# A change to a kernel

A Trainium2 kernel in Tile. Each change is traced through the code before it is run; then its result is given, and at the end why.

## The inputs

From the reference program:

~~~python
D_MODEL = 1024
BATCH = 1
SEQ = 2048
DEPTH = 1
LRU_HEADS = 16
LRU_HEAD_DIM = 64
D_LRU = LRU_HEADS * LRU_HEAD_DIM
SC_GROUPS = 8
SC_GROUP_DIM = 64
D_SC = SC_GROUPS * SC_GROUP_DIM
D_MIX = D_LRU + D_SC
D_IN = 2 * D_LRU + 3 * D_SC
LRU_CONV_WIDTH = 4
SC_CONV_WIDTH = 3
RG_C = 8.0
D_FF = 3 * D_MODEL
FFN_CONV_WIDTH = 3
EPS = 1e-6
kernel_name = "hymba_style_rglru_shortconv_convffn"
_drawn_inputs = setup_inputs
def setup_inputs(seed: int = 0) -> dict:
    key = jax.random.key(seed)
    ks = jax.random.split(key, 20)
    f32 = jnp.float32
    res_scale = (2.0 * DEPTH) ** -0.5
    x = jax.random.normal(ks[0], (BATCH, SEQ, D_MODEL), f32)
    norm1_g = 1.0 + 0.02 * jax.random.normal(ks[1], (DEPTH, D_MODEL), f32)
    w_in = jax.random.normal(ks[2], (DEPTH, D_MODEL, D_IN), f32) * D_MODEL ** -0.5
    lru_conv_w = jax.random.normal(ks[3], (DEPTH, LRU_CONV_WIDTH, D_LRU), f32) * LRU_CONV_WIDTH ** -0.5
    lru_conv_b = 0.02 * jax.random.normal(ks[4], (DEPTH, D_LRU), f32)
    lru_wa = jax.random.normal(ks[5], (DEPTH, LRU_HEADS, LRU_HEAD_DIM, LRU_HEAD_DIM), f32) * LRU_HEAD_DIM ** -0.5
    lru_ba = 0.02 * jax.random.normal(ks[6], (DEPTH, D_LRU), f32)
    lru_wx = jax.random.normal(ks[7], (DEPTH, LRU_HEADS, LRU_HEAD_DIM, LRU_HEAD_DIM), f32) * LRU_HEAD_DIM ** -0.5
    lru_bx = 0.02 * jax.random.normal(ks[8], (DEPTH, D_LRU), f32)
    u = jax.random.uniform(ks[9], (DEPTH, D_LRU), f32, minval=0.9, maxval=0.999)
    a0 = u ** (1.0 / RG_C)
    lru_lambda = jnp.log(a0) - jnp.log1p(-a0)
    sc_conv_w = jax.random.normal(ks[10], (DEPTH, SC_CONV_WIDTH, D_SC), f32) * SC_CONV_WIDTH ** -0.5
    w_out = jax.random.normal(ks[11], (DEPTH, D_MIX, D_MODEL), f32) * D_MIX ** -0.5 * res_scale
    norm2_g = 1.0 + 0.02 * jax.random.normal(ks[12], (DEPTH, D_MODEL), f32)
    w_up = jax.random.normal(ks[13], (DEPTH, D_MODEL, 2 * D_FF), f32) * D_MODEL ** -0.5
    ffn_conv_w = jax.random.normal(ks[14], (DEPTH, FFN_CONV_WIDTH, 2 * D_FF), f32) * FFN_CONV_WIDTH ** -0.5
    w_down = jax.random.normal(ks[15], (DEPTH, D_FF, D_MODEL), f32) * D_FF ** -0.5 * res_scale
    final_g = 1.0 + 0.02 * jax.random.normal(ks[16], (D_MODEL,), f32)
    return {"x": x, "norm1_g": norm1_g, "w_in": w_in, "lru_conv_w": lru_conv_w,
            "lru_conv_b": lru_conv_b, "lru_wa": lru_wa, "lru_ba": lru_ba, "lru_wx": lru_wx,
            "lru_bx": lru_bx, "lru_lambda": lru_lambda, "sc_conv_w": sc_conv_w, "w_out": w_out,
            "norm2_g": norm2_g, "w_up": w_up, "ffn_conv_w": ffn_conv_w, "w_down": w_down,
            "final_g": final_g}
def setup_inputs(seed=0):
    import zlib
    import numpy as np
    out = dict(_drawn_inputs(seed))
    spreads = {}
    factors = {'norm1_g': 3.493,
     'lru_ba': 55.859,
     'lru_bx': 57.883,
     'norm2_g': 17.363,
     'final_g': 8.176,
     'lru_conv_b': 5.713}
    for name, (base, spread) in spreads.items():
        noise = np.random.default_rng([zlib.crc32(name.encode()), seed]).standard_normal(out[name].shape)
        drawn = base * np.exp(spread * noise) if base else spread * noise
        out[name] = __import__('jax').numpy.asarray(drawn.astype(out[name].dtype))
    for name, factor in factors.items():
        out[name] = (out[name] * factor).astype(out[name].dtype)
    return out
~~~

## The kernel

This version passes the check below. Parts that the changes do not touch are left out, as marked.

~~~python
from contextlib import ExitStack
import concourse.bass as bass
import concourse.tile as tile
from concourse import mybir
from concourse._compat import with_exitstack
F32 = mybir.dt.float32
F32R = mybir.dt.float32r
AF = mybir.ActivationFunctionType
ALU = mybir.AluOpType
P = 128
D = 1024
S = 2048
KC = D // P
T = 1024
NB = 512
NH = S // T
NLRU = 8
NSC = 4
NFF = 24
UNITS = [(u[0], int(u[1])) for u in "L0 L1 S0 L2 L3 S1 L4 L5 S2 L6 L7 S3".split()]
EPS = 1e-6
HP = 120
HW = 90
WARM = 11
NOUT = NLRU + NSC
NI = NFF // 2
W_OPS = ["W21", "W11", "W22", "W12"]
S_OPS = ["S1", "S2", "S3", "S4"]
F_OPS = ["B11", "B21", "B22", "T1", "T2", "T3", "T4"]
SWEEPS = [
    ("W11", "B11", True),
    ("S1", "T1", False),
    ("S2", "T2", True),
    ("W12", "B21", False),
    ("S3", "T3", True),
    ("S4", "B22", False),
    ("W22", "T4", True),
]
TAKEN = [
# ... lines 40 to 47 left out
PLACE = {"11": (0, 0), "12": (0, 1), "21": (1, 0), "22": (1, 1)}
O_G1, O_G2, O_GF = 0, 8, 16
O_LCW = 24
O_LCB = O_LCW + 32
O_BA = O_LCB + 8
O_BX = O_BA + 8
O_LAM = O_BX + 8
O_SCW = O_LAM + 8
O_FCW = O_SCW + 12
NPAR = O_FCW + 144
# ... lines 58 to 69 left out
):
    nc = tc.nc
    ctx.enter_context(tc.manual_schedule(engines={mybir.EngineType.PE, mybir.EngineType.SP}))
    cp = ctx.enter_context(tc.tile_pool(name="cp", bufs=1))
    sb = ctx.enter_context(tc.tile_pool(name="sb", bufs=1))
    ub = ctx.enter_context(tc.tile_pool(name="ub", bufs=1))
    dr = ctx.enter_context(tc.tile_pool(name="dr", bufs=1, space=bass.MemoryType.DRAM))
    pp = ctx.enter_context(tc.tile_pool(name="pp", bufs=8, space=bass.MemoryType.PSUM))
    prm = cp.tile([P, NPAR], F32, name="prm")
    nc.sync.dma_start(prm, par)
    ones = cp.tile([P, P], F32, name="ones")
    nc.gpsimd.memset(ones, 1.0 / D)
    ones_r = cp.tile([P, P], F32R, name="ones_r")
    nc.scalar.activation(ones_r, ones, AF.Copy)
    eps = cp.tile([P, 1], F32, name="eps")
    nc.gpsimd.memset(eps, EPS)
    c8 = cp.tile([P, NLRU], F32, name="c8")
    nc8 = cp.tile([P, NLRU], F32, name="nc8")
    xl_halo = cp.tile([P, NLRU, 3], F32, name="xl_halo")
    h_last = cp.tile([P, NLRU], F32, name="h_last")
    p_halo = cp.tile([P, NSC, 2], F32, name="p_halo")
    u_halo = cp.tile([P, 2 * NFF, 2], F32, name="u_halo")
    y_d = [[dr.tile([P, T], F32, name=f"y_d{h}_{k}") for k in range(NOUT)] for h in range(NH)]
    f_d = [{o: [dr.tile([P, 2, NB], F32, name=f"f_d{h}_{o}_{k}") for k in range(NI // 2)] for o in F_OPS} for h in range(NH)]
    s_d = {o: [dr.tile([P, 2, NB], F32, name=f"s_d{o}_{k}") for k in range(NI // 2)] for o in S_OPS}
    x2_d = [[dr.tile([2, P, T], F32, name=f"x2_d{h}_{m}") for m in range(KC // 2)] for h in range(NH)]
    x3_d = [dr.tile([2, P, T], F32, name=f"x3_d{m}") for m in range(KC // 2)]
    def col(o):
        return prm[:, o : o + 1]
    def page(name, tag, bufs):
        return sb.tile([P, 2, NB], F32, name=name, tag=tag, bufs=bufs)
    def act(name):
        return page(name, "act", 28)
    def wpage(name):
        return page(name, "w", 10)
    def tmp(name):
        return page(name, "tmp", 7)
    def big(name, side):
        return ub.tile([P, T + 3], F32, name=name, tag="ab"[side], bufs=2)
    def raw_tile(name):
        return sb.tile([P, 6, NB], F32, name=name, tag="wr", bufs=2)
    def pst(name):
        return pp.tile([P, NB], F32, name=name, tag="ps")
    def pst2(name):
        return [pst(f"{name}_b{b}") for b in range(T // NB)]
    def flat(t):
        return t.rearrange("p a b -> p (a b)")
    def r32(ap):
        return ap.bitcast(F32R)
    def blk(b):
        return slice(b * NB, (b + 1) * NB)
    def decay_rates():
        z = cp.tile([P, NLRU], F32, name="dz")
        t = cp.tile([P, NLRU], F32, name="dt")
        e = cp.tile([P, NLRU], F32, name="de")
        s2 = cp.tile([P, NLRU], F32, name="ds2")
# ... lines 126 to 133 left out
        for _ in range(3):
# ... lines 135 to 146 left out
        nc.vector.tensor_scalar(nc8, t, -8.0, None, ALU.mult)
    waiting = []
    def defer(n, dst, src):
        waiting.append([n, dst, src])
    def tick():
        for w in waiting:
            w[0] -= 1
        while waiting and waiting[0][0] <= 0:
            _, dst, src = waiting.pop(0)
            nc.sync.dma_start(dst, src)
    def split(hi, lo, src):
        nc.scalar.activation(r32(hi), src, AF.Copy)
        nc.vector.tensor_tensor(r32(lo), src, hi, ALU.subtract)
    def mm3(ps, w, x, first, last):
        (whi, wlo), (xhi, xlo) = w, x
        for i, (a, b) in enumerate(((whi, xhi), (whi, xlo), (wlo, xhi))):
            nc.tensor.matmul(ps, r32(a), r32(b), start=(first and i == 0), stop=(last and i == 2))
    gate_raw = {}
    def load_parts(src, name, parts, gate=None):
        tile_ = raw_tile(f"wr_{name}")
        raw = flat(tile_)
        hi = flat(wpage(f"wh_{name}"))
        lo = flat(wpage(f"wl_{name}"))
        n = T // parts
        for i in range(parts):
            ks = slice(i * n, (i + 1) * n)
            nc.sync.dma_start(raw[:, ks], src[:, ks])
            with tc.high_priority(offset=HW):
                split(hi[:, ks], lo[:, ks], raw[:, ks])
            if gate is not None and i == 0:
                gate_raw[gate] = tile_[:, 4, : 2 * P]
                nc.sync.dma_start(gate_raw[gate], w_gate[gate])
            yield hi, lo
    def load_weights(src, name, gate=None):
        out = next(load_parts(src, name, 1, gate))
        tick()
        return out
    def wcol(hl, k):
        s = slice(k * P, (k + 1) * P)
        return hl[0][:, s], hl[1][:, s]
    def product_step(ps, w, x, first, last):
        (whi, wlo), (xhi, xlo) = w, x
        for i, (a, b) in enumerate(((whi, xhi), (whi, xlo), (wlo, xhi))):
            for t in range(T // NB):
                nc.tensor.matmul(
                    ps[t], r32(a), r32(b[:, blk(t)]), start=(first and i == 0), stop=(last and i == 2)
                )
    def product(ps, wts, acts):
        n = len(acts)
        for k in range(n):
            product_step(ps, wcol(wts, k), acts[k], k == 0, k == n - 1)
    def add_square(acc, src, first, name, eng):
        if first:
            nc.scalar.activation(acc, src, AF.Square)
        else:
            sq = flat(tmp(f"sq_{name}"))[:, : src.shape[-1]]
            nc.scalar.activation(sq, src, AF.Square)
            eng.tensor_tensor(acc, acc, sq, ALU.add)
    def mean_split(acc, name):
        n = acc.shape[-1]
        hi = flat(tmp(f"rh_{name}"))[:, :n]
        lo = flat(tmp(f"rl_{name}"))[:, :n]
        with tc.high_priority(offset=HP):
            split(hi, lo, acc)
        return hi, lo
    def inv_rms(acc, name, parts=None):
        n = acc.shape[-1]
        terms = parts or mean_split(acc, name)
        pss = [pst(f"ms_{name}_{t}") for t in range(0, n, NB)]
        for i, x in enumerate(terms):
            for b, p in enumerate(pss):
                nc.tensor.matmul(p, ones_r, r32(x[:, blk(b)]), start=i == 0, stop=i == len(terms) - 1)
        with tc.high_priority(offset=HP):
            y = flat(tmp(f"ry_{name}"))[:, :n]
            for b, p in enumerate(pss):
                nc.scalar.activation(y[:, blk(b)], p, AF.Abs_reciprocal_sqrt, bias=eps)
                nc.vector.scalar_tensor_tensor(acc[:, blk(b)], p, EPS, y[:, blk(b)], ALU.add, ALU.mult)
            nc.vector.scalar_tensor_tensor(acc, acc, -0.5, y, ALU.mult, ALU.mult)
            nc.vector.scalar_tensor_tensor(acc, acc, 1.5, y, ALU.add, ALU.mult)
        return acc
    def with_halo(name, n, half, store, side):
        t = big(name, side)
        if half == 0:
            nc.gpsimd.memset(t[:, 0:n], 0.0)
        else:
            nc.gpsimd.tensor_copy(t[:, 0:n], store)
        return t
    def keep_halo(t, n, half, store):
        if half < NH - 1:
            nc.gpsimd.tensor_copy(store, t[:, T : T + n])
    def conv(dst, src, taps, o_w, bias=None):
        last = taps - 1
        if bias is None:
# ... lines 240 to 244 left out
    def lru_conv(c, half, ps, rs):
        xl = with_halo(f"xl{half}_{c}", 3, half, xl_halo[:, c, :], c % 2)
        evac(xl[:, 3 : 3 + T], ps, rs)
        keep_halo(xl, 3, half, xl_halo[:, c, :])
        cv = flat(act(f"cv{half}_{c}"))
        conv(cv, xl, 4, O_LCW + 4 * c, bias=col(O_LCB + c))
        xc = (flat(act(f"xch{half}_{c}")), flat(act(f"xcl{half}_{c}")))
        split(xc[0], xc[1], cv)
        return xc, cv
    def lru_gate(c, half, ps, rs):
        g = flat(act(f"g{half}_{c}"))
        evac(g, ps, rs)
        return g
    def gate_weights(c, half):
        raw = gate_raw[c]
        gw = flat(act(f"gw{half}_{c}"))
        hi, lo = gw[:, 0 : 2 * P], gw[:, 2 * P : 4 * P]
        with tc.high_priority(offset=HW):
            split(hi, lo, raw)
        return hi, lo
    def lru_gates(c, half, xc, gw):
        pss = []
        for g, name in enumerate("ri"):
            ps = pst2(f"z{name}{half}_{c}")
            product_step(ps, wcol(gw, g), xc, True, True)
            pss.append(ps)
        return pss
# ... lines 272 to 274 left out
        with tc.high_priority(offset=HP):
# ... lines 276 to 294 left out
    def in_product(o, half, acts):
        ps = pst2(f"zin{half}_{o}")
        product(ps, load_weights(w_in[o], f"in{half}_{o}", o - NLRU if NLRU <= o < 2 * NLRU else None), acts)
        return ps
    def evac(dst, ps, rs):
        with tc.high_priority(offset=HP):
            for b, p in enumerate(ps):
                nc.vector.tensor_tensor(dst[:, blk(b)], p, rs[:, blk(b)], ALU.mult)
# ... lines 303 to 319 left out
    def x_prep(half, k, parts=1):
        x = (flat(act(f"x{half}_{k}")) if half == 0 else big(f"x{half}_{k}", k % 2))[:, :T]
        hi = flat(act(f"xh{half}_{k}"))
        lo = flat(act(f"xl{half}_{k}"))
        g = col(O_G1 + k)
        n = T // parts
        for i in range(parts):
            ts = slice(i * n, (i + 1) * n)
            nc.sync.dma_start(x[:, ts], xT[k, :, half * T + i * n : half * T + (i + 1) * n])
            nc.scalar.activation(r32(hi[:, ts]), x[:, ts], AF.Copy, scale=g)
            nc.vector.scalar_tensor_tensor(r32(lo[:, ts]), x[:, ts], g, hi[:, ts], ALU.mult, ALU.subtract)
        return hi, lo, x
    def x_square(half, k, acc, x):
        add_square(acc, x, k == 0, f"a{half}_{k}", nc.vector)
    def first_product(unit):
        kind, c = unit
        return c if kind == "L" else 20 + c
    def in_phase(half, acts, acc, between):
        if half == 0:
            acts = []
            loads = [load_parts(w_in[o], f"in{half}_{o}", KC // 2, g) for o, g in ((0, None), (NLRU, 0))]
            wts = [None, None]
            pss = [pst2(f"zin{half}_{o}") for o in (0, NLRU)]
            xs = []
            for k in range(KC):
                for i, ld in enumerate(loads):
                    wts[i] = next(ld, wts[i])
                hi, lo, x = x_prep(half, k, 2 if k == 0 else 1)
                acts.append((hi, lo))
                xs.append(x)
                for ps, wt in zip(pss, wts):
                    product_step(ps, wcol(wt, k), acts[k], k == 0, k == KC - 1)
            for k in range(KC):
                x_square(half, k, acc, xs[k])
        else:
            pss = [in_product(o, half, acts) for o in (0, NLRU)]
        parts = mean_split(acc, f"a{half}")
        gw = gate_weights(0, half)
        ps_2 = in_product(1, half, acts) if half == 0 else None
        rs = inv_rms(acc, f"a{half}", parts)
        xc, cv = lru_conv(0, half, pss[0], rs)
        if half == 0:
            decay_rates()
        cur = (xc, cv, lru_gate(0, half, pss[1], rs))
        ps_n = None
        for n, (kind, c) in enumerate(UNITS):
            nxt = UNITS[n + 1] if n + 1 < len(UNITS) else None
            if kind == "L":
                if len(cur) < 3:
                    cur = (*cur, lru_gate(c, half, in_product(NLRU + c, half, acts), rs))
                xc, cv, g = cur
                ps_n = ps_2 or in_product(first_product(nxt), half, acts)
                ps_2 = None
                ps_g = in_product(NLRU + nxt[1], half, acts) if n == 0 else None
                if n > 0:
                    gw = gate_weights(c, half)
                gates = lru_gates(c, half, xc, gw)
                if nxt[0] == "L":
                    cur = lru_conv(nxt[1], half, ps_n, rs)
                    if ps_g is not None:
                        cur = (*cur, lru_gate(nxt[1], half, ps_g, rs))
                y = lru_scan(c, half, cv, g, *gates)
            else:
                pr = sc_first(c, half, acts, rs, ps_n)
                y = sc_second(c, half, acts, rs, pr)
                if nxt is not None:
                    ps_n = in_product(first_product(nxt), half, acts)
                    cur = lru_conv(nxt[1], half, ps_n, rs)
            defer(4, y_d[half][n], y)
            between(n)
    def load_k2(src, spilled, t, k, name, ypage):
        raw = raw_tile(f"wr_{name}_{k}")
        w = raw[:, 0:4, :].rearrange("p (k a) c -> p k (a c)", k=2)
        nc.sync.dma_start(w, src[k : k + 2].rearrange("k p m -> p k m"))
        for i in range(2):
            nc.sync.dma_start(raw[:, 4 + i, :], spilled[k + i][:, blk(t)])
        tick()
        out = []
        for i in range(2):
            hi = flat(wpage(f"wh_{name}_{k + i}"))
            lo = flat(wpage(f"wl_{name}_{k + i}"))
            yb = ypage(f"yb_{name}_{k + i}")
            with tc.high_priority(offset=HW):
                split(yb[:, 0, :], yb[:, 1, :], raw[:, 4 + i, :])
                split(hi, lo, w[:, i, :])
            out.append(((hi, lo), yb))
        return out
    def project(half, nk, src, spilled, name, residual, done, beside, late=None, last_k=0):
        step = 0
        for t in range(T // NB):
            pss = [pst(f"{name}{half}_{t}_{i}") for i in range(KC)]
            fin = last_k if t == T // NB - 1 else 0
            held = []
            res = None
            def steps(k, wt, yb, ms):
                for m in ms:
                    mm3(pss[m], wcol(wt, m), (yb[:, 0, :], yb[:, 1, :]), k == 0, k == nk - 1)
            wts = None
            for k in range(nk):
                if k % 2 == 0:
                    wts = load_k2(src, spilled, t, k, f"{name}{half}_{t}", act if last_k else wpage)
                wt, yb = wts[k % 2]
                if k == nk - 4:
                    res = [residual(t, i) for i in range(KC // 2)]
                if t > 0 and late is not None and k < 3:
                    if k == 2:
                        late()
                    steps(k, wt, yb, range(KC - 1))
                    held.append((k, wt, yb))
                    if k == 2:
                        for h in held:
                            steps(*h, (KC - 1,))
                        held = []
                elif k >= nk - fin:
                    held.append((k, wt, yb))
                else:
                    steps(k, wt, yb, range(KC))
                beside(step)
                step += 1
            for i in range(KC // 2):
                for m in (2 * i, 2 * i + 1) if held else ():
                    for h in held:
                        steps(*h, (m,))
                    with tc.high_priority(offset=HP):
                        nc.vector.tensor_tensor(res[i][:, m % 2, :], pss[m], res[i][:, m % 2, :], ALU.add)
                    done(t, i, res[i], m % 2)
                if not held:
                    with tc.high_priority(offset=HP):
                        for m in range(2):
                            nc.vector.tensor_tensor(res[i][:, m, :], pss[2 * i + m], res[i][:, m, :], ALU.add)
                    done(t, i, res[i], None)
    def add_squares(acc, t, i, r, name):
        a = acc[:, blk(t)]
        sq = tmp(f"sq_{name}_{t}_{i}")
        nc.scalar.activation(flat(sq), flat(r), AF.Square)
        if i == 0:
            nc.vector.tensor_tensor(a, sq[:, 0, :], sq[:, 1, :], ALU.add)
        else:
            nc.vector.tensor_tensor(a, a, sq[:, 0, :], ALU.add)
            nc.vector.tensor_tensor(a, a, sq[:, 1, :], ALU.add)
    def res_page(name, side):
        return ub.tile([P, 2, NB], F32, name=name, tag="ab"[side], bufs=2)
    def x_residual(half):
        def get(t, i):
            r = res_page(f"xr{half}_{t}_{i}", i % 2)
            o = half * T + t * NB
            nc.sync.dma_start(r, xT[2 * i : 2 * i + 2, :, o : o + NB].rearrange("m p c -> p m c"))
            return r
        return get
    def x2_residual(half, alloc):
        def get(t, i):
            r = alloc(f"x2r{half}_{t}_{i}")
            nc.sync.dma_start(r, x2_d[half][i][:, :, blk(t)].rearrange("m p c -> p m c"))
            return r
        return get
    def store_pair(dst, t, r, when=1):
        defer(when, dst[:, :, blk(t)].rearrange("m p c -> p m c"), r)
    def h_prep(half, k, rs):
        a = big(f"ha{half}_{k}", 0)[:, :T]
        b = big(f"hb{half}_{k}", 0)[:, :T]
        for t, kk in ((a, k), (b, k + 4)):
            nc.sync.dma_start(t, x2_d[half][kk // 2][kk % 2])
            nc.vector.scalar_tensor_tensor(t, t, col(O_G2 + kk), rs, ALU.mult, ALU.mult)
        c = flat(tmp(f"hc{half}_{k}"))
        q = flat(tmp(f"hq{half}_{k}"))[:, :NB]
        t0, t1 = blk(0), blk(1)
        nc.vector.tensor_tensor(c[:, t0], a[:, t0], a[:, t1], ALU.subtract)
        nc.vector.scalar_tensor_tensor(c[:, t1], c[:, t0], -1.0, b[:, t1], ALU.mult, ALU.subtract)
        nc.vector.tensor_tensor(a[:, t1], b[:, t1], a[:, t1], ALU.subtract)
        nc.vector.scalar_tensor_tensor(q, c[:, t1], -1.0, b[:, t0], ALU.mult, ALU.subtract)
        out = {}
        for t, names in ((a, ("B11", "T3")), (b, ("B21", "B22")), (c, ("T1", "T2"))):
            hi, lo = act(f"hh{names[0]}{half}_{k}"), act(f"hl{names[0]}{half}_{k}")
            split(flat(hi), flat(lo), t)
            for i, n in enumerate(names):
                out[n] = (hi[:, i, :], lo[:, i, :])
        t4 = act(f"ht{half}_{k}")
        split(t4[:, 0, :], t4[:, 1, :], q)
        out["T4"] = (t4[:, 0, :], t4[:, 1, :])
        return out
    def up_weights(half, j):
        n = f"up{half}_{j}"
        raw = raw_tile(f"wr_{n}")
        for dst, ch in ((raw[:, 1:4:2, :], j), (raw[:, 0:3:2, :], NFF + j)):
            nc.sync.dma_start(dst, w_up[ch].rearrange("p (h c) -> p h c", h=2))
        tick()
        def two(lo_i, hi_i, name):
            src = raw[:, lo_i : hi_i + 1 : hi_i - lo_i, :]
            hi, lo = wpage(f"wh{name}_{n}"), wpage(f"wl{name}_{n}")
            split(hi, lo, src)
            return [(hi[:, i, :], lo[:, i, :]) for i in range(2)]
        def add(o, a, b):
            nc.vector.tensor_tensor(raw[:, o, :], raw[:, a, :], raw[:, b, :], ALU.add)
        add(4, 2, 0)
        w11, s1 = two(1, 4, "a")
        add(5, 4, 1)
        w12, s2 = two(3, 5, "b")
        add(1, 1, 0)
        s3, w22 = two(1, 2, "c")
        add(0, 5, 3)
        d = wpage(f"whd_{n}")
        split(d[:, 0, :], d[:, 1, :], raw[:, 0, :])
        return {"W11": w11, "W12": w12, "W22": w22, "S1": s1, "S2": s2, "S3": s3, "S4": (d[:, 0, :], d[:, 1, :])}
    class Pair:
        def __init__(self, half, j, hs, wt):
            self.half, self.j, self.hs, self.wt = half, j, hs, wt
            self.x, self.a, self.c = None, None, None
        def run(self, ps, w, x, first, last):
            hi, lo = self.wt[w]
            for k in range(4):
                s = slice(k * P, (k + 1) * P)
                f, l = first and k == 0, last and k == 3
                for i, (p, o) in enumerate(((hi, 0), (hi, 1), (lo, 0))):
# ... lines 533 to 539 left out
                    )
        def copy(self, dst):
            with tc.high_priority(offset=HP):
                nc.scalar.activation(dst, self.x, AF.Copy)
        def add(self, dst, ps):
            with tc.high_priority(offset=HP):
                nc.vector.tensor_tensor(dst, ps, dst, ALU.add)
# ... lines 547 to 555 left out
        def sum1(self):
            self.c = pst(f"zc{self.half}_{self.j}")
            self.run(self.c, "S1", "T1", True, False)
        def second(self):
            a = pst(f"za{self.half}_{self.j}")
            self.run(a, "W12", "B21", True, True)
            self.add(self.g[0], a)
        def middle(self, between):
            self.run(self.x, "S2", "T2", False, False)
            self.copy(self.g[1])
            between()
            self.run(self.x, "S3", "T3", False, False)
            self.copy(self.n[1])
            self.add(self.n[1], self.c)
        def fourth(self):
            self.run(self.x, "W22", "T4", False, True)
            self.copy(self.n[0])
            keep_halo(self.un, 2, self.half, u_halo[:, NFF + self.j, :])
        def end(self):
            self.run(self.c, "S4", "B22", False, True)
            self.add(self.g[1], self.c)
            keep_halo(self.ug, 2, self.half, u_halo[:, self.j, :])
    even = []
    def up_rest(half, j, ug, un):
        cg, cu = flat(tmp(f"cg{half}_{j}")), flat(tmp(f"cu{half}_{j}"))
        conv(cu, un, 3, O_FCW + 3 * (NFF + j))
        conv(cg, ug, 3, O_FCW + 3 * j)
        nc.scalar.activation(cg, cg, AF.Gelu_apprx_tanh)
        nc.vector.scalar_tensor_tensor(cu, cg, -1.0, cu, ALU.mult, ALU.mult)
        when = {NFF - 2: 3, NFF - 1: 6}.get(j, 1)
        i = j // 2
        def put(op, src):
            defer(when, f_d[half][op][i // 2][:, i % 2, :], src)
        t0, t1 = blk(0), blk(1)
        if j % 2 == 0:
            put("B11", cu[:, t0])
            even.append(cu)
            return
        a, b, c, d = even.pop(), cu, cg, flat(tmp(f"tt{half}_{j}"))
        put("B21", b[:, t0])
        put("B22", b[:, t1])
        nc.vector.tensor_tensor(c[:, t0], a[:, t0], a[:, t1], ALU.subtract)
        nc.vector.tensor_tensor(d[:, t0], b[:, t1], a[:, t1], ALU.subtract)
        nc.vector.scalar_tensor_tensor(c[:, t1], c[:, t0], -1.0, b[:, t1], ALU.mult, ALU.subtract)
        nc.vector.scalar_tensor_tensor(d[:, t1], c[:, t1], -1.0, b[:, t0], ALU.mult, ALU.subtract)
        put("T1", c[:, t0])
        put("T2", c[:, t1])
        put("T3", d[:, t0])
        put("T4", d[:, t1])
    def up_phase(half, hs, between):
        wts = [up_weights(half, 0), up_weights(half, 1)]
        cur = Pair(half, 0, hs, wts[0])
        cur.begin()
        cur.sum1()
        for j in range(NFF):
            if j + 2 < NFF:
                wts.append(up_weights(half, j + 2))
            nxt = Pair(half, j + 1, hs, wts[j + 1]) if j + 1 < NFF else None
            if nxt is None:
                cur.middle(cur.sum1)
                cur.second()
                cur.fourth()
            else:
                cur.middle(cur.second)
                nxt.begin()
                cur.fourth()
                if j + 2 < NFF:
                    nxt.sum1()
            cur.end()
            up_rest(half, j, cur.ug, cur.un)
            cur = nxt
            between(j)
    def down_sums(i):
        a, b, c = tmp(f"sa{i}"), tmp(f"sb{i}"), tmp(f"sc{i}")
        for o, dst in zip(W_OPS, (a[:, 0, :], a[:, 1, :], b[:, 0, :], b[:, 1, :])):
            nc.sync.dma_start(dst, w_down[W_OPS.index(o), i // 2].rearrange("p (k c) -> p k c", k=2)[:, i % 2, :])
        add = nc.vector.tensor_tensor
        add(c[:, 0, :], a[:, 0, :], b[:, 0, :], ALU.add)
        add(c[:, 1, :], c[:, 0, :], a[:, 1, :], ALU.add)
        add(a[:, 0, :], a[:, 0, :], a[:, 1, :], ALU.add)
        add(b[:, 1, :], c[:, 1, :], b[:, 1, :], ALU.add)
        for o, src in zip(S_OPS, (c[:, 0, :], c[:, 1, :], a[:, 0, :], b[:, 1, :])):
            defer(3, s_d[o][i // 2][:, i % 2, :], src)
    def sums_at(first, i0, also=None):
        def between(n):
            if also is not None:
                also(n)
            if first <= n < first + NI // 2:
                down_sums(i0 + n - first)
        return between
    def sweeps(half, wsrc, fsrc, ni, name, residual, done, beside, tail=0):
        keep = None
        res = {}
        step = 0
        for s, (wo, fo, on_x) in enumerate(SWEEPS):
            if s == 0:
                xs = [pst(f"{name}x{half}_{m}") for m in range(4)]
            ps = xs if on_x else [pst(f"{name}y{half}_{s}_{m}") for m in range(4)]
            first, last = s == 0 or not on_x, s == len(SWEEPS) - 1
            held = []
            def mm(ms, wt, ft, i, k):
                for m in ms:
                    c = slice(m * P, (m + 1) * P)
                    w = (wt[0][:, k, c], wt[1][:, k, c])
                    for n, (p, x) in enumerate(((w[0], ft[0]), (w[0], ft[1]), (w[1], ft[0]))):
                        nc.tensor.matmul(
                            ps[m],
                            r32(p),
                            r32(x[:, k, :]),
                            start=first and i == 0 and n == 0,
                            stop=(last or not on_x) and i == ni - 1 and n == 2,
                            skip_group_check=True,
                        )
            for i2 in range(ni // 2):
                raw = raw_tile(f"wr_{name}{half}_{s}_{i2}")
                nc.sync.dma_start(raw[:, 0:2, :], wsrc(wo, i2))
                nc.sync.dma_start(raw[:, 2:4, :], fsrc[fo][i2])
                tick()
                parts = []
                with tc.high_priority(offset=HW):
                    for o, n in ((0, "w"), (2, "f")):
                        hi, lo = wpage(f"{n}h_{name}{half}_{s}_{i2}"), wpage(f"{n}l_{name}{half}_{s}_{i2}")
                        split(hi, lo, raw[:, o : o + 2, :])
                        parts.append((hi, lo))
                if i2 == 1:
                    for key, _, _ in TAKEN[s]:
                        if key not in res:
                            res[key] = [residual(key, p) for p in range(2)]
                for k in range(2):
                    if last and 2 * i2 + k >= ni - tail:
                        held.append((*parts, 2 * i2 + k, k))
                    else:
                        mm(range(4), *parts, 2 * i2 + k, k)
                beside(step)
                step += 1
            for m in range(4):
                for h in held:
                    mm((m,), *h)
                for key, sign, final in TAKEN[s]:
                    r = res[key][m // 2][:, m % 2, :]
                    with tc.high_priority(offset=HP):
                        nc.vector.tensor_tensor(r, r, ps[m], ALU.add if sign > 0 else ALU.subtract)
                    if final:
                        done(key, m, res[key][m // 2])
    def nothing(_):
        pass
    warm = pst("warm")
    for i in range(WARM):
        nc.tensor.matmul(warm[:, :P], ones, ones, start=True, stop=True)
    def acc_tile(name):
        return flat(tmp(f"ss_{name}"))
    ss1 = [None, None]
    ss2 = [None, None]
    ss1[0] = acc_tile("a0")
    in_phase(0, None, ss1[0], sums_at(3, 0))
    x1 = []
    ss1[1] = acc_tile("a1")
    ss2[0] = acc_tile("b0")
    def x1_beside(s):
        if s in (4, 5, 6, 7, 16, 17, 18, 19):
            hi, lo, x = x_prep(1, len(x1))
            x_square(1, len(x1), ss1[1], x)
            x1.append((hi, lo))
    def out_done(half):
        def done(t, i, r, part):
            store_pair(x2_d[half][i], t, r)
            add_squares(ss2[half], t, i, r, f"b{half}")
        return done
    project(0, NOUT, w_out, y_d[0], "o", x_residual(0), out_done(0), x1_beside)
    rs2 = [[], []]
    def late_mean(acc, name, out, first):
        held = []
        def between(n):
            if n == first:
                held.append(mean_split(acc, name))
            elif n == first + 1:
                out.append(inv_rms(acc, name, held[0]))
        return between
    in_phase(1, x1, ss1[1], sums_at(3, NI // 2, late_mean(ss2[0], "b0", rs2[0], 1)))
    hs = [[], []]
    ss2[1] = acc_tile("b1")
    def h_beside(half, at):
        def beside(s):
            if s in at:
                hs[half].append(h_prep(half, len(hs[half]), rs2[half][0]))
        return beside
    project(1, NOUT, w_out, y_d[1], "o", x_residual(1), out_done(1), h_beside(0, (3, 6, 16, 18)))
    up_phase(0, hs[0], late_mean(ss2[1], "b1", rs2[1], 1))
    ss3 = acc_tile("c0")
    def down_w(o, i2):
        if o in W_OPS:
            return w_down[W_OPS.index(o), i2].rearrange("p (k c) -> p k c", k=2)
        return s_d[o][i2]
    def down_residual(half, alloc):
        def get(key, p):
            mh, t = PLACE[key]
            r = alloc(key, f"x2r{half}_{key}_{p}")
            nc.sync.dma_start(r, x2_d[half][2 * mh + p][:, :, blk(t)].rearrange("m p c -> p m c"))
            return r
        return get
    def down0_done(key, m, r):
        if m % 2 == 0:
            return
        mh, t = PLACE[key]
        store_pair(x3_d[2 * mh + m // 2], t, r, 2 if key == "21" else 4)
        add_squares(ss3, t, 0 if key in ("11", "22") and m == 1 else 1, r, f"c0{key}{m}")
    sweeps(
        0,
        down_w,
        f_d[0],
        NI,
        "d",
        down_residual(0, lambda key, n: res_page(n, "21 12".split().index(key)) if key in ("21", "12") else act(n)),
        down0_done,
        h_beside(1, (4, 12, 25, 34)),
    )
    rs3 = []
    up_phase(1, hs[1], late_mean(ss3, "c0", rs3, 1))
    def scaled(ap, m, rs):
        nc.vector.scalar_tensor_tensor(ap, ap, col(O_GF + m), rs, ALU.mult, ALU.mult)
    accl = [flat(tmp(f"ss_l{t}"))[:, :NB] for t in range(2)]
    kept = {}
    terms = []
    def down1_beside(s):
        if s >= 4 and s % 4 == 0 and s // 4 <= KC // 2:
            i = s // 4 - 1
            for m in range(2):
                t = act(f"fx{i}_{m}")
                nc.sync.dma_start(flat(t), x3_d[i][m])
                scaled(flat(t), 2 * i + m, rs3[0])
                defer(1, yT[2 * i + m, :, 0:T], flat(t))
        if s == 6 * (NI // 2) + 1:
            finish_block(1, inv_rms(accl[1], "l1"))
    def finish_block(t, rs):
        for key in ("12", "22") if t else ("11", "21"):
            mh = PLACE[key][0]
            for p, r in enumerate(kept[key]):
# ... lines 793 to 796 left out
                defer(4, yT[c : c + 2, :, o : o + NB].rearrange("m p c -> p m c"), r)
    def down1_done(key, m, r):
        t = PLACE[key][1]
        if m % 2 == 0:
            kept.setdefault(key, []).append(r)
        with tc.high_priority(offset=HP if key == "21" else 0):
            if key == "21" and m == 3:
                sq = flat(tmp("sq_last"))[:, :NB]
                nc.scalar.activation(sq, r[:, 1, :], AF.Square)
                terms.extend(mean_split(sq, "l2"))
                return
            add_square(accl[t], r[:, m % 2, :], key in ("11", "22") and m == 0, f"l{key}_{m}", nc.vector)
            if key == "21" and m == 2:
                terms.extend(mean_split(accl[0], "l0"))
    sweeps(1, down_w, f_d[1], NI, "d", down_residual(1, lambda key, n: act(n)), down1_done, down1_beside, tail=4)
    finish_block(0, inv_rms(accl[0], "l0", terms))
    while waiting:
        tick()
def _cols(a):
    import numpy as np
    a = np.asarray(a)
    return a.reshape(-1, P).T
def _taps(a):
    import numpy as np
    a = np.asarray(a)
    k, c = a.shape
    return a.reshape(k, c // P, P).transpose(2, 1, 0).reshape(P, -1)
def _arrange(i):
    import numpy as np
    f = {k: np.asarray(v) for k, v in i.items()}
    x = f["x"]
    out = {}
    out["xT"] = x[0].T.reshape(KC, P, S)
    out["w_in"] = f["w_in"][0].reshape(KC, P, 28, P).transpose(2, 1, 0, 3).reshape(28, P, D)
    wg = np.zeros((NLRU, P, 2, P), x.dtype)
    for g, name in enumerate(("lru_wa", "lru_wx")):
        w = f[name][0].reshape(NLRU, 2, 64, 64)
        wg[:, 0:64, g, 0:64] = w[:, 0]
        wg[:, 64:128, g, 64:128] = w[:, 1]
    out["w_gate"] = wg.reshape(NLRU, P, 2 * P)
    w = f["w_out"][0].reshape(NOUT, P, D)
    out["w_out"] = w[[c if kind == "L" else NLRU + c for kind, c in UNITS]]
    w = f["w_down"][0].reshape(NI // 2, 2, 2, P, 2, NB)
    out["w_down"] = np.stack(
        [w[:, :, kh, :, mh].transpose(0, 2, 1, 3).reshape(NI // 2, P, T) for mh, kh in ((1, 0), (0, 0), (1, 1), (0, 1))]
    )
    out["w_up"] = f["w_up"][0].reshape(KC, P, 2 * NFF, P).transpose(2, 1, 0, 3).reshape(2 * NFF, P, D)
    out["par"] = np.concatenate(
        [
            _cols(f["norm1_g"][0]),
            _cols(f["norm2_g"][0]),
            _cols(f["final_g"]),
            _taps(f["lru_conv_w"][0]),
            _cols(f["lru_conv_b"][0]),
            _cols(f["lru_ba"][0]),
            _cols(f["lru_bx"][0]),
            _cols(f["lru_lambda"][0]),
            _taps(f["sc_conv_w"][0]),
            _taps(f["ffn_conv_w"][0]),
        ],
        axis=1,
    )
    return {k: np.ascontiguousarray(v) for k, v in out.items()}
_INS = ["xT", "w_in", "w_gate", "w_out", "w_up", "w_down", "par"]
def kernel(**inputs):
    import numpy as np
    import concourse.bacc as bacc
    from concourse.bass_utils import run_bass_kernel_spmd
# ... lines 865 to 867 left out
    for name in _INS:
        a = arranged[name]
        arrays[f"in_{name}"] = a
        args.append(nc.dram_tensor(f"in_{name}", a.shape, mybir.dt.from_np(a.dtype), kind="ExternalInput").ap())
    args.append(nc.dram_tensor("out_yT", (KC, P, S), F32, kind="ExternalOutput").ap())
# ... lines 873 to 878 left out
~~~

## The check

Each version is built for the chip and then run in the instruction-level simulator with its race detector on. The run must end, and the outputs must be finite and agree with the reference within bounds. A version can fail by a data race, a semaphore race, a deadlock, NaN or inf, wrong values, a read of memory that it has not written, or a refusal by the build. The simulator fills memory that was never written with NaN and refuses most reads of bytes that still belong to an earlier tile. Tile gives a tile its slot at its first write; tiles of one tag take their slots in the order in which the code first writes them, while other ready work may be reordered; a deadlock over slots is found when the kernel is built.

## Change 1, to the kernel above

~~~diff
--- before.py
+++ after.py
@@ -24,6 +24,7 @@
 WARM = 11
 NOUT = NLRU + NSC
 NI = NFF // 2
+NO = NOUT // 2
 W_OPS = ["W21", "W11", "W22", "W12"]
 S_OPS = ["S1", "S2", "S3", "S4"]
 F_OPS = ["B11", "B21", "B22", "T1", "T2", "T3", "T4"]
@@ -89,9 +90,12 @@
     h_last = cp.tile([P, NLRU], F32, name="h_last")
     p_halo = cp.tile([P, NSC, 2], F32, name="p_halo")
     u_halo = cp.tile([P, 2 * NFF, 2], F32, name="u_halo")
-    y_d = [[dr.tile([P, T], F32, name=f"y_d{h}_{k}") for k in range(NOUT)] for h in range(NH)]
-    f_d = [{o: [dr.tile([P, 2, NB], F32, name=f"f_d{h}_{o}_{k}") for k in range(NI // 2)] for o in F_OPS} for h in range(NH)]
-    s_d = {o: [dr.tile([P, 2, NB], F32, name=f"s_d{o}_{k}") for k in range(NI // 2)] for o in S_OPS}
+    def blocks(name, ops, n):
+        return {o: [dr.tile([P, 2, NB], F32, name=f"{name}_{o}_{k}") for k in range(n // 2)] for o in ops}
+    y_d = [blocks(f"y_d{h}", F_OPS, NO) for h in range(NH)]
+    f_d = [blocks(f"f_d{h}", F_OPS, NI) for h in range(NH)]
+    so_d = blocks("so_d", S_OPS, NO)
+    sd_d = blocks("sd_d", S_OPS, NI)
     x2_d = [[dr.tile([2, P, T], F32, name=f"x2_d{h}_{m}") for m in range(KC // 2)] for h in range(NH)]
     x3_d = [dr.tile([2, P, T], F32, name=f"x3_d{m}") for m in range(KC // 2)]
     def col(o):
@@ -385,69 +389,25 @@
                 if nxt is not None:
                     ps_n = in_product(first_product(nxt), half, acts)
                     cur = lru_conv(nxt[1], half, ps_n, rs)
-            defer(4, y_d[half][n], y)
+            if n % 2 == 0:
+                put(y_d[half], 4, n // 2, "B11", y[:, blk(0)])
+                even = y
+            else:
+                c, d = flat(tmp(f"yc{half}_{n}")), flat(tmp(f"yd{half}_{n}"))
+                combine(y_d[half], 4, n // 2, even, y, c, d)
             between(n)
-    def load_k2(src, spilled, t, k, name, ypage):
-        raw = raw_tile(f"wr_{name}_{k}")
-        w = raw[:, 0:4, :].rearrange("p (k a) c -> p k (a c)", k=2)
-        nc.sync.dma_start(w, src[k : k + 2].rearrange("k p m -> p k m"))
-        for i in range(2):
-            nc.sync.dma_start(raw[:, 4 + i, :], spilled[k + i][:, blk(t)])
-        tick()
-        out = []
-        for i in range(2):
-            hi = flat(wpage(f"wh_{name}_{k + i}"))
-            lo = flat(wpage(f"wl_{name}_{k + i}"))
-            yb = ypage(f"yb_{name}_{k + i}")
-            with tc.high_priority(offset=HW):
-                split(yb[:, 0, :], yb[:, 1, :], raw[:, 4 + i, :])
-                split(hi, lo, w[:, i, :])
-            out.append(((hi, lo), yb))
-        return out
-    def project(half, nk, src, spilled, name, residual, done, beside, late=None, last_k=0):
-        step = 0
-        for t in range(T // NB):
-            pss = [pst(f"{name}{half}_{t}_{i}") for i in range(KC)]
-            fin = last_k if t == T // NB - 1 else 0
-            held = []
-            res = None
-            def steps(k, wt, yb, ms):
-                for m in ms:
-                    mm3(pss[m], wcol(wt, m), (yb[:, 0, :], yb[:, 1, :]), k == 0, k == nk - 1)
-            wts = None
-            for k in range(nk):
-                if k % 2 == 0:
-                    wts = load_k2(src, spilled, t, k, f"{name}{half}_{t}", act if last_k else wpage)
-                wt, yb = wts[k % 2]
-                if k == nk - 4:
-                    res = [residual(t, i) for i in range(KC // 2)]
-                if t > 0 and late is not None and k < 3:
-                    if k == 2:
-                        late()
-                    steps(k, wt, yb, range(KC - 1))
-                    held.append((k, wt, yb))
-                    if k == 2:
-                        for h in held:
-                            steps(*h, (KC - 1,))
-                        held = []
-                elif k >= nk - fin:
-                    held.append((k, wt, yb))
-                else:
-                    steps(k, wt, yb, range(KC))
-                beside(step)
-                step += 1
-            for i in range(KC // 2):
-                for m in (2 * i, 2 * i + 1) if held else ():
-                    for h in held:
-                        steps(*h, (m,))
-                    with tc.high_priority(offset=HP):
-                        nc.vector.tensor_tensor(res[i][:, m % 2, :], pss[m], res[i][:, m % 2, :], ALU.add)
-                    done(t, i, res[i], m % 2)
-                if not held:
-                    with tc.high_priority(offset=HP):
-                        for m in range(2):
-                            nc.vector.tensor_tensor(res[i][:, m, :], pss[2 * i + m], res[i][:, m, :], ALU.add)
-                    done(t, i, res[i], None)
+    def put(dst, when, i, op, src):
+        defer(when, dst[op][i // 2][:, i % 2, :], src)
+    def combine(dst, when, i, a, b, c, d):
+        t0, t1 = blk(0), blk(1)
+        nc.vector.tensor_tensor(c[:, t0], a[:, t0], a[:, t1], ALU.subtract)
+        nc.vector.tensor_tensor(d[:, t0], b[:, t1], a[:, t1], ALU.subtract)
+        nc.vector.scalar_tensor_tensor(c[:, t1], c[:, t0], -1.0, b[:, t1], ALU.mult, ALU.subtract)
+        nc.vector.scalar_tensor_tensor(d[:, t1], c[:, t1], -1.0, b[:, t0], ALU.mult, ALU.subtract)
+        for op, src in zip(
+            ("T1", "T2", "B21", "T3", "B22", "T4"), (c[:, t0], c[:, t1], b[:, t0], d[:, t0], b[:, t1], d[:, t1])
+        ):
+            put(dst, when, i, op, src)
     def add_squares(acc, t, i, r, name):
         a = acc[:, blk(t)]
         sq = tmp(f"sq_{name}_{t}_{i}")
@@ -459,17 +419,13 @@
             nc.vector.tensor_tensor(a, a, sq[:, 1, :], ALU.add)
     def res_page(name, side):
         return ub.tile([P, 2, NB], F32, name=name, tag="ab"[side], bufs=2)
-    def x_residual(half):
-        def get(t, i):
-            r = res_page(f"xr{half}_{t}_{i}", i % 2)
+    def x_residual(half, alloc):
+        def get(key, p):
+            mh, t = PLACE[key]
+            r = alloc(key, f"xr{half}_{key}_{p}")
+            c = 4 * mh + 2 * p
             o = half * T + t * NB
-            nc.sync.dma_start(r, xT[2 * i : 2 * i + 2, :, o : o + NB].rearrange("m p c -> p m c"))
-            return r
-        return get
-    def x2_residual(half, alloc):
-        def get(t, i):
-            r = alloc(f"x2r{half}_{t}_{i}")
-            nc.sync.dma_start(r, x2_d[half][i][:, :, blk(t)].rearrange("m p c -> p m c"))
+            nc.sync.dma_start(r, xT[c : c + 2, :, o : o + NB].rearrange("m p c -> p m c"))
             return r
         return get
     def store_pair(dst, t, r, when=1):
@@ -583,25 +539,11 @@
         nc.scalar.activation(cg, cg, AF.Gelu_apprx_tanh)
         nc.vector.scalar_tensor_tensor(cu, cg, -1.0, cu, ALU.mult, ALU.mult)
         when = {NFF - 2: 3, NFF - 1: 6}.get(j, 1)
-        i = j // 2
-        def put(op, src):
-            defer(when, f_d[half][op][i // 2][:, i % 2, :], src)
-        t0, t1 = blk(0), blk(1)
         if j % 2 == 0:
-            put("B11", cu[:, t0])
+            put(f_d[half], when, j // 2, "B11", cu[:, blk(0)])
             even.append(cu)
-            return
-        a, b, c, d = even.pop(), cu, cg, flat(tmp(f"tt{half}_{j}"))
-        put("B21", b[:, t0])
-        put("B22", b[:, t1])
-        nc.vector.tensor_tensor(c[:, t0], a[:, t0], a[:, t1], ALU.subtract)
-        nc.vector.tensor_tensor(d[:, t0], b[:, t1], a[:, t1], ALU.subtract)
-        nc.vector.scalar_tensor_tensor(c[:, t1], c[:, t0], -1.0, b[:, t1], ALU.mult, ALU.subtract)
-        nc.vector.scalar_tensor_tensor(d[:, t1], c[:, t1], -1.0, b[:, t0], ALU.mult, ALU.subtract)
-        put("T1", c[:, t0])
-        put("T2", c[:, t1])
-        put("T3", d[:, t0])
-        put("T4", d[:, t1])
+        else:
+            combine(f_d[half], when, j // 2, even.pop(), cu, cg, flat(tmp(f"tt{half}_{j}")))
     def up_phase(half, hs, between):
         wts = [up_weights(half, 0), up_weights(half, 1)]
         cur = Pair(half, 0, hs, wts[0])
@@ -625,23 +567,24 @@
             up_rest(half, j, cur.ug, cur.un)
             cur = nxt
             between(j)
-    def down_sums(i):
+    def sums(src, dst, i):
         a, b, c = tmp(f"sa{i}"), tmp(f"sb{i}"), tmp(f"sc{i}")
-        for o, dst in zip(W_OPS, (a[:, 0, :], a[:, 1, :], b[:, 0, :], b[:, 1, :])):
-            nc.sync.dma_start(dst, w_down[W_OPS.index(o), i // 2].rearrange("p (k c) -> p k c", k=2)[:, i % 2, :])
+        for o, t in zip(W_OPS, (a[:, 0, :], a[:, 1, :], b[:, 0, :], b[:, 1, :])):
+            nc.sync.dma_start(t, src[W_OPS.index(o), i // 2].rearrange("p (k c) -> p k c", k=2)[:, i % 2, :])
         add = nc.vector.tensor_tensor
         add(c[:, 0, :], a[:, 0, :], b[:, 0, :], ALU.add)
         add(c[:, 1, :], c[:, 0, :], a[:, 1, :], ALU.add)
         add(a[:, 0, :], a[:, 0, :], a[:, 1, :], ALU.add)
         add(b[:, 1, :], c[:, 1, :], b[:, 1, :], ALU.add)
-        for o, src in zip(S_OPS, (c[:, 0, :], c[:, 1, :], a[:, 0, :], b[:, 1, :])):
-            defer(3, s_d[o][i // 2][:, i % 2, :], src)
-    def sums_at(first, i0, also=None):
+        for o, t in zip(S_OPS, (c[:, 0, :], c[:, 1, :], a[:, 0, :], b[:, 1, :])):
+            put(dst, 3, i, o, t)
+    def sums_at(src, dst, at, also=None):
         def between(n):
             if also is not None:
                 also(n)
-            if first <= n < first + NI // 2:
-                down_sums(i0 + n - first)
+            for i, m in enumerate(at):
+                if m == n:
+                    sums(src, dst, i)
         return between
     def sweeps(half, wsrc, fsrc, ni, name, residual, done, beside, tail=0):
         keep = None
@@ -707,21 +650,40 @@
     ss1 = [None, None]
     ss2 = [None, None]
     ss1[0] = acc_tile("a0")
-    in_phase(0, None, ss1[0], sums_at(3, 0))
+    in_phase(0, None, ss1[0], sums_at(w_out, so_d, range(2, 2 + NO)))
     x1 = []
     ss1[1] = acc_tile("a1")
     ss2[0] = acc_tile("b0")
     def x1_beside(s):
-        if s in (4, 5, 6, 7, 16, 17, 18, 19):
+        if s % 2 == 0 and 2 <= s <= 2 * KC:
             hi, lo, x = x_prep(1, len(x1))
             x_square(1, len(x1), ss1[1], x)
             x1.append((hi, lo))
-    def out_done(half):
-        def done(t, i, r, part):
-            store_pair(x2_d[half][i], t, r)
-            add_squares(ss2[half], t, i, r, f"b{half}")
+    def wsrc(w, sums):
+        def get(o, i2):
+            if o in W_OPS:
+                return w[W_OPS.index(o), i2].rearrange("p (k c) -> p k c", k=2)
+            return sums[o][i2]
+        return get
+    def store_done(dst, acc, name):
+        def done(key, m, r):
+            if m % 2 == 0:
+                return
+            mh, t = PLACE[key]
+            store_pair(dst[2 * mh + m // 2], t, r, 2 if key == "21" else 4)
+            add_squares(acc, t, 0 if key in ("11", "22") and m == 1 else 1, r, f"{name}{key}{m}")
         return done
-    project(0, NOUT, w_out, y_d[0], "o", x_residual(0), out_done(0), x1_beside)
+    out_w = wsrc(w_out, so_d)
+    sweeps(
+        0,
+        out_w,
+        y_d[0],
+        NO,
+        "o",
+        x_residual(0, lambda key, n: act(n)),
+        store_done(x2_d[0], ss2[0], "b0"),
+        x1_beside,
+    )
     rs2 = [[], []]
     def late_mean(acc, name, out, first):
         held = []
@@ -731,7 +693,12 @@
             elif n == first + 1:
                 out.append(inv_rms(acc, name, held[0]))
         return between
-    in_phase(1, x1, ss1[1], sums_at(3, NI // 2, late_mean(ss2[0], "b0", rs2[0], 1)))
+    in_phase(
+        1,
+        x1,
+        ss1[1],
+        sums_at(w_down, sd_d, (0, 1, 2, 2, 3, 4, 5, 5, 6, 7, 8, 8), late_mean(ss2[0], "b0", rs2[0], 1)),
+    )
     hs = [[], []]
     ss2[1] = acc_tile("b1")
     def h_beside(half, at):
@@ -739,13 +706,21 @@
             if s in at:
                 hs[half].append(h_prep(half, len(hs[half]), rs2[half][0]))
         return beside
-    project(1, NOUT, w_out, y_d[1], "o", x_residual(1), out_done(1), h_beside(0, (3, 6, 16, 18)))
+    def res_alloc(key, n):
+        return res_page(n, 1) if key == "12" else tmp(n) if key == "21" else act(n)
+    sweeps(
+        1,
+        out_w,
+        y_d[1],
+        NO,
+        "o",
+        x_residual(1, res_alloc),
+        store_done(x2_d[1], ss2[1], "b1"),
+        h_beside(0, (2, 6, 10, 15)),
+    )
     up_phase(0, hs[0], late_mean(ss2[1], "b1", rs2[1], 1))
     ss3 = acc_tile("c0")
-    def down_w(o, i2):
-        if o in W_OPS:
-            return w_down[W_OPS.index(o), i2].rearrange("p (k c) -> p k c", k=2)
-        return s_d[o][i2]
+    down_w = wsrc(w_down, sd_d)
     def down_residual(half, alloc):
         def get(key, p):
             mh, t = PLACE[key]
@@ -753,12 +728,6 @@
             nc.sync.dma_start(r, x2_d[half][2 * mh + p][:, :, blk(t)].rearrange("m p c -> p m c"))
             return r
         return get
-    def down0_done(key, m, r):
-        if m % 2 == 0:
-            return
-        mh, t = PLACE[key]
-        store_pair(x3_d[2 * mh + m // 2], t, r, 2 if key == "21" else 4)
-        add_squares(ss3, t, 0 if key in ("11", "22") and m == 1 else 1, r, f"c0{key}{m}")
     sweeps(
         0,
         down_w,
@@ -766,7 +735,7 @@
         NI,
         "d",
         down_residual(0, lambda key, n: res_page(n, "21 12".split().index(key)) if key in ("21", "12") else act(n)),
-        down0_done,
+        store_done(x3_d, ss3, "c0"),
         h_beside(1, (4, 12, 25, 34)),
     )
     rs3 = []
@@ -821,6 +790,11 @@
     a = np.asarray(a)
     k, c = a.shape
     return a.reshape(k, c // P, P).transpose(2, 1, 0).reshape(P, -1)
+def _blocks(w, n):
+    import numpy as np
+    w = w.reshape(n // 2, 2, 2, P, 2, NB)
+    at = ((1, 0), (0, 0), (1, 1), (0, 1))
+    return np.stack([w[:, :, kh, :, mh].transpose(0, 2, 1, 3).reshape(n // 2, P, T) for mh, kh in at])
 def _arrange(i):
     import numpy as np
     f = {k: np.asarray(v) for k, v in i.items()}
@@ -835,11 +809,8 @@
         wg[:, 64:128, g, 64:128] = w[:, 1]
     out["w_gate"] = wg.reshape(NLRU, P, 2 * P)
     w = f["w_out"][0].reshape(NOUT, P, D)
-    out["w_out"] = w[[c if kind == "L" else NLRU + c for kind, c in UNITS]]
-    w = f["w_down"][0].reshape(NI // 2, 2, 2, P, 2, NB)
-    out["w_down"] = np.stack(
-        [w[:, :, kh, :, mh].transpose(0, 2, 1, 3).reshape(NI // 2, P, T) for mh, kh in ((1, 0), (0, 0), (1, 1), (0, 1))]
-    )
+    out["w_out"] = _blocks(w[[c if kind == "L" else NLRU + c for kind, c in UNITS]], NO)
+    out["w_down"] = _blocks(f["w_down"][0], NI)
     out["w_up"] = f["w_up"][0].reshape(KC, P, 2 * NFF, P).transpose(2, 1, 0, 3).reshape(2 * NFF, P, D)
     out["par"] = np.concatenate(
         [
~~~

### Trace

1. Hunks in diff order.
- `NO = 6` is added.
- DRAM tiles: `y_d` becomes Strassen blocks (7 ops x 3 tiles of `[P, 2, NB]`), and `s_d` splits into `so_d` (3 tiles per op) and `sd_d` (6 per op).
- `in_phase`: the full-row store of `y` becomes `put` on even n and `combine` on odd n. `combine` takes two new `tmp` pages, `yc` and `yd`, and all its stores are deferred by 4.
- `load_k2` and `project` are removed; `put` and `combine` move outside `up_rest`. `x_residual` is keyed by `PLACE`.
- `up_rest` uses the shared helpers. `down_sums` becomes `sums(src, dst, i)` and `sums_at` takes a list of units.
- The driver: output products go through `sweeps` (PSUM tag `ps`, tags `w` and `wr`). Half 0 sums `w_out` at units 2 to 7. Half 1 sums `w_down` at `(0, 1, 2, 2, 3, 4, 5, 5, 6, 7, 8, 8)`.
- `res_alloc` uses `ab`, `tmp` and `act`; `store_done` is shared; the host uses `_blocks`.
- The line `return page(name, "tmp", 7)` is untouched.

2. Does the host layout match the sweeps? `_blocks(w, 6)` reshapes 12 x 128 rows by 1024 columns to `(3, 2, 2, P, 2, NB)`: pair-of-pairs, inner pair, row half kh, P, column half mh, NB. The stack has shape `(4, 3, P, 1024)`, and `src[..., i // 2].rearrange("p (k c) -> p k c", k=2)[:, i % 2, :]` picks pair i. `put(y_d[half], 4, n // 2, "B11", ...)` indexes the same pair, since units 2i and 2i+1 are the two kh rows. For `w_down` the formula equals the removed one. This closes.

3. Are the `y_d` blocks issued to DRAM before they are read? The last `B11` is put at n=10 with count 4 and lies in tile 5 // 2 = 2. Unit S3 calls `sc_first` and `sc_second`; their bodies are left out, though both take `acts` and two of the three S products remain, which suggests 2 ticks. Sweep 0 then ticks once after each load, at i2=0 and i2=1, giving 4, and reads tile 2 at i2=2. On that count the store is issued first; the count itself rests on unprinted lines. The n=11 blocks `T1`.. go out at the tick of sweep 1, i2=0, ahead of the `T1` tile 2 read at i2=2.

4. How many `tmp` slots are held during `in_phase(0)`? The pool gives tag `tmp` 7 slots. `rs` is `acc`, the page `ss_a0`, read by every later `evac`: 1 slot. `sums` takes 3 pages and releases them only after the deferred stores `put(dst, 3, i, o, t)`. `combine` takes 2, released after stores with count 4. SP is under `manual_schedule`, so its DMAs keep code order, and a deferred store stands where its `tick` runs.

5. Ticks by hand, half 0.
- n=1 (L1, odd): `combine` takes `yc0_1` and `yd0_1`, count 4. `sums_at` does nothing there.
- n=2 (S0): two S products (see step 3) and `in_product(first_product(nxt))` give 3 ticks, so those entries stand at 1. `put` for `B11` is queued with 4. Then `between(2)` runs `sums(w_out, so_d, 0)`: `sa0`, `sb0`, `sc0`, with stores queued at 3.
- n=3 (L2): `cur` came from `lru_conv` alone, so `len(cur) < 3` makes one `in_product`. `ps_2` is None, so `ps_n` makes a second. `ps_g` needs n == 0. That is 2 ticks. The n=1 entries go out and free their pages. The n=2 `B11` entry stands at 2 and the sums entries at 1: not issued.
- `lru_scan` is partly left out, but it receives no `acts` and has no visible load; any scratch of its own only adds pressure.
- Then `combine` for n=3 takes `yc0_3` and `yd0_3`.

6. What is live when `between(3)` calls `sums(..., 1)`? `ss_a0` (1), `sa0`, `sb0`, `sc0` (3), `yc0_3`, `yd0_3` (2): 6 pages whose last use is later in the code. `sa1` takes slot 7. `sb1`'s first write is `nc.sync.dma_start(t, src[...])` with `t = b[:, 0, :]`, and it needs an eighth slot.

7. Could some release reach it? The three pages of sums 0 are released by their stores on SP, which `tick` places at the next `load_weights` (unit 4), after this DMA in SP order; `yc0_3` and `yd0_3` have count 4 and come later still. `ss_a0` is read by every later `evac`. So the SP queue stops at the load of `sb1` while the stores that would free a slot stand behind it on the same queue. Other engines cannot issue those stores. If the S unit ticked a different number of times at n=2, the n=3 count would not change: sums 0 is queued after those ticks, and only the 2 ticks of n=3 intervene, so its entries still stand at 1.

8. Does the same count contradict the version before? There sums began at n=3. At n=4 (L3) 2 ticks left the first sums at 1, and live pages were `ss_a0` + 3 + 3 = 7, an exact fit with 7 slots. The two pages of `combine` raise that to 9, so the budget was already full and the difference is exactly the added pages.

9. Half 1 is tighter still. At n=0 sums 0 takes 3 pages beside `ss_a1` and `ss_b0`. At n=1 there is one tick (`ps_n`), and `combine` adds 2: 7 live. `mean_split` of `b0` then wants `rh` and `rl`, and `sums(..., 1)` three more, with the stores of sums 0 still unissued. It would lock as well, but half 0 comes first.

10. Remaining places. Sweeps' PSUM: 4 X banks plus 4 Y banks equal 8, one bank per `[P, NB]` fp32 tile, as the down product uses. `add`-type operands in `combine` are SBUF fp32 views on VectorE, which are legal. `x1_beside` makes 8 preps at steps 2, 4, .. 16 of 42, in range. `h_beside(0, (2, 6, 10, 15))` makes four. DRAM tiles `so_d` and `sd_d` have the names their readers use.

11. Weighing. Values and names line up on the printed lines. The `tmp` tag does not: nine pages for seven slots at unit 3 of half 0, with the freeing stores behind the blocked load on in-order SP. This holds on every schedule, since the SP order is fixed and slots follow first-write order. The forecast is a deadlock over slots, found when the kernel is built.

Verdict before the run: it deadlocks (chance of passing: 4 in 100).

### Result

The version deadlocked.

~~~text
DeadlockException: Deadlock detected!
Tile pr0_2_2027 (needed by I-2028, InstMemset from kernel.py::234) is waiting for a slot of tag 'a' of pool 'ub' (bufs=2); all of that tag's slots are held by pr0_1_1438, xl0_4_1574.
Tile sb1_1200 (needed by I-1204, InstDMACopy from kernel.py::573) is waiting for a slot of tag 'tmp' of pool 'sb' (bufs=7); all of that tag's slots are held by sa0_1009, sa1_1199, sb0_1010, sc0_1011, ss_a0_271, yc0_3_1193, yd0_3_1194.
If the tiles on a line above must be live at the same time, raise bufs= for their tag or give some of them another tag.
  line 844, in kernel: with tile.TileContext(nc) as tc:
~~~

## Trying a fix

Steps 5 to 7 found it: `sb1` waits on the seven pages listed; the line on `pr0_2` in `ub` likely follows. Step 9's half 1 overflows even without `yc` and `yd`: `rh` and `rl` meet `sums`, and units 2, 5, 8 double it. Both need mending; `act` has room.

~~~diff
--- before.py
+++ after.py
@@ -394,5 +394,5 @@
                 even = y
             else:
-                c, d = flat(tmp(f"yc{half}_{n}")), flat(tmp(f"yd{half}_{n}"))
+                c, d = flat(act(f"yc{half}_{n}")), flat(act(f"yd{half}_{n}"))
                 combine(y_d[half], 4, n // 2, even, y, c, d)
             between(n)
@@ -579,9 +579,9 @@
         for o, t in zip(S_OPS, (c[:, 0, :], c[:, 1, :], a[:, 0, :], b[:, 1, :])):
             put(dst, 3, i, o, t)
-    def sums_at(src, dst, at, also=None):
+    def sums_at(src, dst, at, also=None, i0=0):
         def between(n):
             if also is not None:
                 also(n)
-            for i, m in enumerate(at):
+            for i, m in enumerate(at, i0):
                 if m == n:
                     sums(src, dst, i)
@@ -651,5 +651,10 @@
     ss2 = [None, None]
     ss1[0] = acc_tile("a0")
-    in_phase(0, None, ss1[0], sums_at(w_out, so_d, range(2, 2 + NO)))
+    in_phase(
+        0,
+        None,
+        ss1[0],
+        sums_at(w_down, sd_d, range(2 + NO, NOUT), sums_at(w_out, so_d, range(2, 2 + NO))),
+    )
     x1 = []
     ss1[1] = acc_tile("a1")
@@ -698,5 +703,5 @@
         x1,
         ss1[1],
-        sums_at(w_down, sd_d, (0, 1, 2, 2, 3, 4, 5, 5, 6, 7, 8, 8), late_mean(ss2[0], "b0", rs2[0], 1)),
+        sums_at(w_down, sd_d, range(3, 11), late_mean(ss2[0], "b0", rs2[0], 1), 4),
     )
     hs = [[], []]
~~~

One `sums` per unit leaves at most one earlier set unstored. Half 0 needs 1 + 3 + 3 pages; half 1 needs 2 + 3 + 2 for the SP loads, and `sc` waits off SP. The twelve `w_down` indices stay covered, 0 to 3 then 4 to 11. The risk is `act`: printed uses reach about 24 of 28, but `lru_scan` scratch is not printed, and the sweeps at 42 steps are untested. Chance of passing: 66 in 100.

The patched version passed the check.

The pass confirms that the patched build finds slots and its values hold; it was not run on a chip. The patch cures the fault; half 1's lock was counted, never run, and no hunk ran alone. It gives up `act` headroom and moves four `w_down` sums into half 0. "the sweeps at 42 steps" is false: 21. "printed uses reach about 24 of 28" is false: four `h_prep` calls take 28.

## Why change 1 failed

The deciding rule comes from the check: tiles of one tag get slots at their first writes, in code order. Under `manual_schedule` SP also keeps code order, so a load cannot wait for a store that stands behind it. Before the change the full-row store of `y` took no `tmp` pages, and two sets of `sums` beside `ss_a0` just fitted the seven slots.

On a chip. The build stops while the instructions are being ordered, so no program exists and nothing reaches a chip.

The trace in hindsight. Steps 5 to 7 decided it.

Step 7, "which `tick` places at the next `load_weights` (unit 4)", is false: after that tick sums 0 is at 0, but the n=2 `B11` entry heads the list at 1. The stores come at the second load of unit 4, which is later still.

Step 10, "16 of 42", is false: `beside(step)` runs once per `i2`, so 7 sweeps of 3 give 21 steps. Step 16 remains in range.

The S-unit tick counts in steps 3 and 5 rested on left-out lines; step 7 removed that dependence for the deadlock.

The patched version avoids the build-up of step 9: half 1 starts sums at n=3, one per unit, and `combine` takes no `tmp` page.

To carry over. When a change adds pages to a tag whose pages are freed by deferred stores on an in-order queue, count the live pages at each later load into that tag, using the ticks actually run. Check also whether an older entry at the head of the deferred list holds back stores that are already due.
